# A change to a kernel

A Trainium2 kernel in raw Bass. Each change is traced through the code before it is run; then its result is given, and at the end why.

## The inputs

From the reference program:

~~~python
D_MODEL = 1024
BATCH = 1
SEQ = 1024
DEPTH = 2
EPS = 1e-6
D_ATT = D_MODEL // 2
D_HY = D_MODEL - D_ATT
ATT_HEADS = 4
ATT_V_DIM = D_ATT // ATT_HEADS
ATT_QK_DIM = ATT_V_DIM // 2
ROPE_DIM = ATT_QK_DIM // 4
ROPE_THETA = 500000.0
Q_BLOCK = 128
HY_SHORT_CONV = 3
HY_EMB_BANDS = 16
HY_EMB_DIM = 1 + 2 * HY_EMB_BANDS
HY_FILTER_FF = 64
HY_TARGET = 1e-2
HY_FAST_DECAY = 0.3
HY_SLOW_DECAY = 1.5
HY_MIN_DECAY = math.log(HY_TARGET) / HY_SLOW_DECAY
HY_MAX_DECAY = math.log(HY_TARGET) / HY_FAST_DECAY
IN_EVEN = 3 * D_ATT + 3 * D_HY
ML_HEADS = 4
ML_V_DIM = D_MODEL // ML_HEADS
ML_QK_DIM = ML_V_DIM // 2
ML_CHUNK = 128
SHORT_CONV = 3
ML_QK_W = 2 * ML_HEADS * ML_QK_DIM
IN_ODD = ML_QK_W + 2 * D_MODEL + 4 * ML_HEADS
N_GROUPS = 4
EXPERTS_PER_GROUP = 8
N_EXPERTS = N_GROUPS * EXPERTS_PER_GROUP
TOP_K = 2
D_EXPERT = D_MODEL // 2
MOE_BLOCK = 128
N_EVEN = (DEPTH + 1) // 2
N_ODD = DEPTH // 2
kernel_name = 'hybrid_diffattn_hyena_mlstm_hmoe_encoder'
~~~

The reference program's inputs, by name, type and shape:

~~~text
x: float32 [1, 1024, 1024]
mix_norm: float32 [2, 1024]
ffn_norm: float32 [2, 1024]
ev_w_in: float32 [1, 1024, 3072]
ev_q_norm: float32 [1, 64]
ev_k_norm: float32 [1, 64]
ev_lam_q1: float32 [1, 64]
ev_lam_k1: float32 [1, 64]
ev_lam_q2: float32 [1, 64]
ev_lam_k2: float32 [1, 64]
ev_subln: float32 [1, 128]
ev_hy_conv_w: float32 [1, 3, 1536]
ev_hy_conv_b: float32 [1, 1536]
ev_hy_f_w1: float32 [1, 33, 64]
ev_hy_f_b1: float32 [1, 64]
ev_hy_f_freq: float32 [1, 64]
ev_hy_f_w2: float32 [1, 64, 64]
ev_hy_f_b2: float32 [1, 64]
ev_hy_f_w3: float32 [1, 64, 1024]
ev_hy_skip: float32 [1, 512]
ev_w_out: float32 [1, 1024, 1024]
od_w_in: float32 [1, 1024, 3088]
od_conv_w: float32 [1, 3, 1024]
od_conv_b: float32 [1, 1024]
od_gate_b: float32 [1, 16]
od_out_norm: float32 [1, 1024]
od_w_out: float32 [1, 1024, 1024]
moe_wg: float32 [2, 1024, 4]
moe_bg: float32 [2, 4]
moe_we: float32 [2, 1024, 32]
moe_be: float32 [2, 32]
moe_w1: float32 [2, 32, 1024, 512]
moe_w3: float32 [2, 32, 1024, 512]
moe_w2: float32 [2, 32, 512, 1024]
~~~

## The kernel

This version passes the check below. Parts that the changes do not touch are left out, as marked.

~~~python
from collections import namedtuple
from contextlib import ExitStack
import numpy as np
import concourse.bass as bass
from concourse import mybir
F32 = mybir.dt.float32
F32R = mybir.dt.float32r
I32 = mybir.dt.int32
ALU = mybir.AluOpType
ACT = mybir.ActivationFunctionType
AX = mybir.AxisListType.X
P = 128
D = 1024
T = 1024
NT = T // P
KD = D // P
HALF = 512
EPS = 1e-6
AH = 4
# ... lines 20 to 23 left out
HC = 512 // P
# ... lines 25 to 28 left out
CH = 256
MH = 4
# ... lines 31 to 35 left out
GATE_ROWS = 6
# ... lines 37 to 47 left out
S_ATT, S_HY, S_OUT0, S_MOE0 = 0, 3, 6, 8
# ... lines 49 to 59 left out
def build(nc, I, out):
    ctx = ExitStack()
    with ctx:
# ... lines 63 to 77 left out
        def take(n):
            assert n <= POOL, n
            return pool[:n]
# ... lines 81 to 90 left out
        def sb(stack, name, shape, dt=F32, side=None):
            return stack.enter_context(nc.sbuf_tensor(name, shape, dt, side=side))
        xs = nc.dram_tensor("x_scratch", (T, D), F32).ap()
# ... lines 94 to 96 left out
        def sb_pair(stack, name, shape):
            at = -(-nc.sbuf_base // 32) * 32
            t = sb(stack, name, shape)
            return t, nc.alloc_sbuf_tensor_at(name + "_rest", shape, F32R, offset=at)
# ... lines 101 to 103 left out
        ones = sb(ctx, "ones", [P, P])
# ... lines 105 to 108 left out
        psum = ctx.enter_context(nc.psum_tensor("psum", [P, 8, 512], F32))
        def half_chunk(w, c0):
            return w[:, c0:c0 + HALF].rearrange("(k p) c -> p k c", p=P)
        def chunk_src(n):
# ... lines 113 to 122 left out
            layer, m = (0, n - S_MOE0) if n < S_ML else (1, n - S_MOE1)
# ... lines 124 to 145 left out
        def chunk_wait(pe, n):
            pe.wait_ge(chunk_in[n % RING], 16 * (n // RING + 1))
        def wide(n):
            return ring[:, n % RING, :].rearrange("p (k c) -> p k c", k=8)
        def wide_rest(n):
            return ring_rest[:, n % RING, :].rearrange("p (k c) -> p k c", k=8)
        def rest_of(out, whole, high):
            return nc.vector.tensor_tensor(out, whole, high.bitcast(F32), ALU.subtract)
        def idle_products(bank, n):
            for _ in range(n):
                nc.tensor.transpose(psum[:, bank, 0:P], ident[:], ident[:])
# ... lines 157 to 161 left out
        def attention_project(q, kH, kL, v, src, gain):
# ... lines 163 to 166 left out
            with ExitStack() as st:
# ... lines 168 to 174 left out
                wH = sb(st, "w_high_qk", [P, 2, 8, HALF], F32R)
                xH = sb(st, "x_high_qk", [P, 2, KD, P], F32R)
                xL = sb(st, "x_rest_qk", [P, 2, KD, P], F32R)
                ss, ms, sd, rs = (sb(st, f"{n}_x", [P, NT]) for n in ("ss", "ms", "sd", "rs"))
# ... lines 179 to 185 left out
                with nc.Block(no_gpsimd_drain=True) as block:
# ... lines 187 to 259 left out
                    def _(act):
# ... lines 261 to 305 left out
                        for i in range(STEPS):
# ... lines 307 to 317 left out
                            nc.scalar.activation(stat[:, 1, i % 2, :], stat[:, 0, i % 2, :], ACT.Sqrt,
                                                 scale=(64.0 if i < NT else 1.0)).then_inc(root_ok, 1)
# ... lines 320 to 333 left out
                    def _(dve):
# ... lines 335 to 384 left out
                        def row_norm(j):
                            if j < NT:
                                dve.wait_ge(row_root, j + 1)
                                nc.vector.reciprocal(rs[:, j:j + 1], sd[:, j:j + 1]).then_inc(row_recip, 1)
# ... lines 389 to 404 left out
                        for i in range(STEPS):
# ... lines 406 to 410 left out
                            ).then_inc(summed, 1)
                            dve.wait_ge(summed, i + 1)
# ... lines 413 to 430 left out
        def attention(q, kH, kL, v, o):
            (scored, max_neg, expd, comb, turned_lo, turned_hi, wt_lo, wt_hi, summed, o_copied, lam_in, lam_ok,
             chain, q_high, q_rest) = take(15)
            with ExitStack() as st:
# ... lines 435 to 450 left out
                with nc.Block(no_gpsimd_drain=True) as block:
                    @block.sync
                    def _(sp):
                        for n, name in enumerate(("ev_lam_q1", "ev_lam_q2", "ev_lam_k1", "ev_lam_k2")):
                            sp.dma_start(lam[:, n, :], I[name].partition_broadcast(P)).then_inc(lam_in, 16)
                    @block.tensor
                    def _(pe):
# ... lines 458 to 485 left out
                        def values(i, half):
# ... lines 487 to 494 left out
                            if half:
                                last.then_inc(summed, 1)
# ... lines 497 to 558 left out
                    def _(act):
# ... lines 560 to 566 left out
                        def move(i, half):
                            act.wait_ge(turned_hi if half else turned_lo, i + 1)
                            if i >= 2:
                                act.wait_ge(summed, i - 1)
                            nc.scalar.copy(wT[:, i % 2, 4 * half:4 * half + 4, :].rearrange("p k t -> p (k t)"),
                                           psum[:, TB, :]).then_inc(wt_hi if half else wt_lo, 1)
                        def keep(i):
                            h, j = divmod(i, NT)
                            act.wait_ge(summed, i + 1)
                            nc.scalar.activation(o[:, j, h * DV:(h + 1) * DV], psum[:, OB, (i % 2) * DV:(i % 2 + 1) * DV],
                                                 ACT.Copy, scale=r[:, i, 0:1]).then_inc(o_copied, 1)
# ... lines 578 to 594 left out
        def marks_at(layer):
            at, gates_at = (0, 2) if layer else (6, 4)
            A = xnL[:, at:at + 2, :].rearrange("p c n -> p (c n)").rearrange("p (k j s) -> p k j s", k=2, j=NT)
# ... lines 598 to 604 stand in the diff
            x_in, x_out, xn_out, gate_in = pool[25:28], pool[28:31], pool[31:33], pool[33:35]
            (ready, shifted, expd, picked, placed, factors, marked, listed, slots_ok, met, blank) = pool[35:46]
            logit_read, places_read, totalled = pool[46:49]
            slots, slot_gate, xg, M, F, gH, gL, incl, cst, tok = (
                lists.slots, lists.slot_gate, lists.xg, lists.M, lists.F, lists.gH, lists.gL, lists.incl, lists.cst,
                lists.tok)
# ... lines 611 to 622 stand in the diff
                else:
                    xr, sq = t("x_res", [P, 3, D])[:], t("sq", [P, D])[:]
                    xt = t("x_turned", [P, 2, KD, P])[:]
# ... lines 626 to 645 left out
                both = t("both", [P, NT, NE], F32R)
# ... lines 647 to 649 left out
                A, B = marks_at(layer)
# ... lines 651 to 653 left out
                MAGIC = 1.5 * 2.0 ** 23
                rows = xsrc.rearrange("(j p) d -> p j d", p=P)
# ... lines 656 to 661 stand in the diff
                    return slice(4 * half, 4 * half + 4)
                def cols(c):
                    return slice(512 * c, 512 * c + 512)
                def part(n):
                    return slice(2 * (n % PARTS), 2 * (n % PARTS) + 2)
# ... lines 667 to 670 left out
                def y_source(j, half):
                    if hs is None:
                        return yT[:, quad(half), j * P:(j + 1) * P]
                    return bank4(turn_bank(j, half))
                with nc.Block(no_gpsimd_drain=True) as block:
                    @block.sync
                    def _(sp):
# ... lines 678 to 690 left out
                        if hs is not None:
                            sp.dma_start(h_bc[:], head_gain.partition_broadcast(P)).then_inc(head_in, 16)
# ... lines 693 to 702 left out
                        for j in range(NT):
                            load_gate(j + 4)
                            sp.wait_ge(added, 2 * j + 2)
# ... lines 706 to 732 left out
                    def _(pe):
                        def turn_y(j, half):
# ... lines 735 to 741 left out
                            for k in range(4):
                                at = (4 * half + k) * P
                                last = nc.tensor.transpose(psum[:, turn_bank(j, half), k * P:(k + 1) * P], hs[:, j, at:at + P], ident[:])
                            last.then_inc(turned, 1)
                        def project(j, c):
                            if j >= 2:
                                pe.wait_ge(added, 2 * j - 3 + c)
                            for k in range(KD):
                                if c == 1 and k == (2 if j == NT - 1 else 4) and j:
                                    if j == NT - 1:
                                        early_places(1)
                                    logits(j - 1, 0)
# ... lines 754 to 761 stand in the diff
                        def turn_x(j, half):
                            if j and half == 0:
                                pe.wait_ge(copied_lo, j)
                                pe.wait_ge(copied_hi, j)
                            pe.wait_ge(added, 2 * j + half + 1)
# ... lines 767 to 836 left out
                        pe.wait_ge(marked, 4)
                        list_slots(7, 8).then_inc(listed, 1)
                        for j in range(NT):
# ... lines 840 to 848 stand in the diff
                        def split_y(j, half):
                            if j >= NT:
                                return
                            if j >= 2 and half == 0:
                                act.wait_ge(proj, 2 * j - 2)
                            if hs is not None:
                                act.wait_ge(turned, 2 * j + half + 1)
                            nc.scalar.copy(yH[:, j % 2, quad(half), :], y_source(j, half)).then_inc(y_high, 1)
                        def h_squares(j):
                            if hs is None or j >= NT:
# ... lines 859 to 865 left out
                        def h_roots(j):
# ... lines 867 to 869 left out
                            nc.scalar.activation(h_sd[:, j, :], h_ms[:, j, :], ACT.Sqrt).then_inc(h_root, 1)
                        def move(j):
# ... lines 872 to 874 left out
                            nc.scalar.copy(xt[:, j % 2, 0:4, :], bank4(XT)).then_inc(copied_lo, 1)
                        if hs is None:
                            split_y(0, 0)
                            split_w(0)
                            split_w(1)
# ... lines 880 to 885 stand in the diff
                            h_roots(0)
                            split_w(1)
# ... lines 888 to 900 left out
                        nc.scalar.copy(upperR[:], upper[:]).then_inc(ready, 1)
                        nc.scalar.copy(onesR[:], ones[:]).then_inc(ready, 1)
                        for j in range(NT):
# ... lines 904 to 912 left out
                            act.wait_ge(added, 2 * j + 2)
                            if j:
                                act.wait_ge(squared, j)
                            nc.scalar.activation(sq, xr[:, j % 3, :], ACT.Square,
                                                 accum_out=ss[:, j:j + 1]).then_inc(squared, 1)
                            act.wait_ge(mean_ok, j + 1)
                            nc.scalar.activation(sd[:, j:j + 1], ms[:, j:j + 1], ACT.Sqrt).then_inc(root_ok, 1)
# ... lines 920 to 927 left out
                    def _(dve):
                        V = nc.vector
                        did = Tally(chain)
                        def step(ins):
# ... lines 932 to 938 stand in the diff
                            if j >= NT:
                                return
                            dve.wait_ge(y_high, 2 * j + half + 1)
                            rest_of(yL[:, j % 2, quad(half), :], y_source(j, half), yH[:, j % 2, quad(half), :]
                                    ).then_inc(y_rest, 1)
                        def h_means(j):
                            if hs is None or j >= NT:
# ... lines 946 to 970 left out
                        def add(j, c):
# ... lines 972 to 974 left out
                            V.tensor_tensor(xr[:, j % 3, cols(c)], xr[:, j % 3, cols(c)], psum[:, 2 * (j % 2) + c, :],
                                            ALU.add).then_inc(added, 1)
                        def scale_of(j):
                            one_ = slice(j, j + 1)
                            dve.wait_ge(squared, j + 1)
                            V.tensor_scalar(ms[:, one_], ss[:, one_], 1.0 / D, EPS, ALU.mult, ALU.add).then_inc(mean_ok, 1)
                            h_scale(j + 3)
                            dve.wait_ge(root_ok, j + 1)
                            V.reciprocal(rs[:, one_], sd[:, one_]).then_inc(recip_ok, 1)
# ... lines 984 to 1059 left out
                        def pick_experts(js):
# ... lines 1061 to 1066 left out
                            V.tensor_tensor(both[:, js, :], M[:, 0, js, :], M[:, 1, js, :], ALU.add).then_inc(picked, 1)
# ... lines 1068 to 1150 left out
        def hyena_project(z, yT, xnH, o, gain, post, hidden, consts):
# ... lines 1152 to 1154 left out
            with ExitStack() as st:
                sq = sb(st, "sq_att", [P, 2, AH * DV])
                ss, ms, sd, rs = (sb(st, f"{n}_att", [P, NT, AH]) for n in ("ss", "ms", "sd", "rs"))
# ... lines 1158 to 1162 left out
                wH = sb(st, "w_high_hy", [P, 2, KD, P], F32R)
# ... lines 1164 to 1185 left out
                with nc.Block(no_gpsimd_drain=True) as block:
# ... lines 1187 to 1236 left out
                    def _(act):
# ... lines 1238 to 1269 left out
                        for i in range(STEPS):
# ... lines 1271 to 1283 left out
                            if i == MLP - 2:
                                act.wait_ge(squared, NT)
                                act.dma_start(w3b, I["hy_w3"][1]).then_inc(back_in, 16)
# ... lines 1287 to 1289 left out
                    def _(dve):
# ... lines 1291 to 1305 left out
                        def both_directions():
                            dve.wait_ge(mlp_in, 16 * 7)
                            dve.wait_ge(back_in, 16)
                            for s, op in ((0, ALU.add), (1, ALU.subtract)):
                                rows = slice(s * FF, (s + 1) * FF)
                                nc.vector.tensor_tensor(w3[rows, :], w3[rows, :], w3b[rows, :], op).then_inc(summed, 1)
# ... lines 1312 to 1315 left out
                        def scale(j):
                            dve.wait_ge(root_ok, j + 1)
                            dve.wait_ge(chain, did(nc.vector.reciprocal(rs[:, j, :], sd[:, j, :])))
# ... lines 1319 to 1322 left out
                            ins.then_inc(scaled, 1)
                        def split_w(i):
                            if i < STEPS:
                                dve.wait_ge(w_high, i + 1)
                                rest_of(block_of(wide_rest, i), block_of(wide, i), wH[:, i % 2, :, :]
                                        ).then_inc(w_rest, 1)
                        split_w(0)
                        for n in range(4):
                            dve.wait_ge(x_high, n + 1)
                            rest_of(xnL[x_piece(n)], xnT[x_piece(n)], xnH[x_piece(n)]).then_inc(x_rest, 1)
# ... lines 1333 to 1372 left out
        def hyena_filter(z, zT, hidden, consts, hs, hd, hinv, tab):
# ... lines 1374 to 1377 left out
            with ExitStack() as st:
# ... lines 1379 to 1384 left out
                with nc.Block(no_gpsimd_drain=True) as block:
                    @block.sync
                    def _(sp):
                        for kt in range(FT):
                            sp.dma_start(tab[:, kt, :, :, :], I["c_dft"][kt]).then_inc(tab_in, 16)
# ... lines 1390 to 1423 left out
                    def _(act):
# ... lines 1425 to 1430 left out
                        for n in range(NT):
# ... lines 1432 to 1438 left out
                            if n == 0:
                                act.wait_ge(sized, 1)
                                nc.scalar.activation(total[0:1, :], hs[0:1, 0, :], ACT.Abs).then_inc(patched, 1)
                            if n % 2 == 0:
                                act.wait_ge(turned, n + 1)
                                nc.scalar.copy(zT[:, n, :], psum[:, 4, :]).then_inc(moved[0], 1)
# ... lines 1445 to 1453 left out
                    def _(dve):
# ... lines 1455 to 1460 left out
                        for n in range(NT):
# ... lines 1462 to 1470 left out
                            if n % 2:
                                dve.wait_ge(turned, n + 1)
                                nc.vector.tensor_copy(zT[:, n, :], psum[:, 5, :]).then_inc(moved[1], 1)
                        larger(NT - 1)
                        dve.wait_ge(normed, 1)
                        nc.vector.tensor_scalar(row[:], psum[0:1, SUM, :], EPS, None, ALU.add).then_inc(row_ok, 1)
                        dve.wait_ge(normed, 2)
# ... lines 1478 to 1485 stand in the diff
                skip = sb(st, "hy_skip", [P, HC])
                KR = sb(st, "filter_freq", [P, 8, CH])
                ZR = sb(st, "signal_freq", [P, 8, CH])
                G = sb(st, "freq_sums", [P, 8, CH])
                Wt = sb(st, "freq_back", [P, 2, 8, CH])
# ... lines 1491 to 1494 left out
                def inverse_table(kt, part, s):
                    return both[:, 8 * kt + 4 * part + s, 0:CH]
                def way_back(u):
                    c, kt, cols = of(u)
                    return both[:, 8 * kt:8 * kt + 8, CH:2 * CH] if c else Wt[:, kt, :, :]
                def back_bank(c, i):
                    return i if c else 4 + i
                COS, NSIN, NCOS1, SIN3 = 0, 1, 8, 9
                def forward_order(u, what):
                    return 8 * u + 4 * what
# ... lines 1505 to 1511 stand in the diff
                        sp.dma_start(skip[:], I["hy_skip"]).then_inc(skip_in, 16)
                        sp.wait_ge(done, forward_order(1, 0) + 4)
                        for kt in range(FT):
                            sp.dma_start(both[:, 8 * kt:8 * kt + 8, 0:CH], I["c_idft"][kt]).then_inc(inv_in[kt], 16)
                    @block.tensor
                    def _(pe):
                        def result(bank, half, kt, pieces):
                            n = 2 * len(pieces)
                            for i, (a, src, r) in enumerate(pieces):
                                for mt in range(2):
                                    last = nc.tensor.matmul(psum[:, bank, CH * half:CH * half + CH],
                                                            tab[:, kt, a, mt, :], src[:, 2 * r + mt, :],
# ... lines 1524 to 1543 left out
                        def forward(u, what, plan):
                            c, kt, cols = of(u)
                            for bank, halves in enumerate(plan):
                                n = forward_order(u, what) + bank
                                if n >= 4:
                                    pe.wait_ge(copied, n - 3)
                                for half, pieces in enumerate(halves):
                                    last = result(bank, half, kt, pieces)
                                last.then_inc(done, 1)
                        def inverse(u):
                            c, kt, cols = of(u)
                            W = way_back(u)
                            pe.wait_ge(inv_in[kt], 16)
                            pe.wait_ge(w_ok, u + 1)
                            for i in range(4):
                                if kt == 0 and c:
                                    pe.wait_ge(copied, forward_order(UNITS - 1, 1) + i + 1)
# ... lines 1561 to 1567 left out
                                last.then_inc(back, 1)
# ... lines 1569 to 1573 left out
                        inverse(0)
                        signal(2)
                        filter_(3)
# ... lines 1577 to 1582 stand in the diff
                        def keep(u, what):
                            for bank in range(4):
                                n = forward_order(u, what) + bank
                                act.wait_ge(done, n + 1)
                                if u and bank == 0:
                                    act.wait_ge(w_ok if what else k_done, u)
                                dst = (ZR if what else KR)[:, 2 * bank:2 * bank + 2, :]
                                nc.scalar.copy(dst.rearrange("p a b -> p (a b)"), psum[:, bank, :]).then_inc(copied, 1)
                        for u in range(UNITS):
                            keep(u, 0)
                            keep(u, 1)
                            if u == 0:
                                act.wait_ge(skip_in, 16)
# ... lines 1596 to 1601 stand in the diff
                        did = Tally(chain)
                        def op(out, a, b, how):
                            return did(V.tensor_tensor(out, a, b, how))
                        def four(tile):
                            return tile.rearrange("p (j s) c -> p j s c", s=2)
                        def turn_filter(u):
                            dve.wait_ge(copied, forward_order(u, 0) + 4)
                            op(G[:, 0:2, :], KR[:, 0:2, :], KR[:, 2:4, :], ALU.add)
                            n = op(G[:, 2:4, :], KR[:, 0:2, :], KR[:, 2:4, :], ALU.subtract)
                            dve.wait_ge(chain, n)
                            op(KR[:, 0:4, :], G[:, 0:4, :], KR[:, 4:8, :], ALU.add)
# ... lines 1613 to 1622 left out
                        def turn_signal(u):
                            dve.wait_ge(copied, forward_order(u, 1) + 4)
# ... lines 1625 to 1629 left out
                        def product(u):
                            f, h, g = four(ZR[:]), four(KR[:]), four(G[:])
                            if u >= 2:
                                dve.wait_ge(back, 4 * (u - 1))
# ... lines 1634 to 1641 left out
                            V.tensor_tensor(g[:, :, 1, :], g[:, :, 1, :], h[:, :, 0, :], ALU.add).then_inc(k_done, 1)
                            dve.wait_ge(k_done, u + 1)
                            dve.wait_ge(chain, did.n)
                        def turn_back(u):
                            op(ZR[:, 0:4, :], G[:, 0:4, :], G[:, 4:8, :], ALU.add)
                            n = op(ZR[:, 4:8, :], G[:, 0:4, :], G[:, 4:8, :], ALU.subtract)
                            dve.wait_ge(chain, n)
                            if u == 2:
# ... lines 1650 to 1656 stand in the diff
                                V.scalar_tensor_tensor(out=result_of(c, i),
                                                       in0=psum[:, back_bank(c, i), :].rearrange("p (s m) -> p s m", s=2),
                                                       scalar=hinv[:, ct:ct + 1], in1=times(z[:, ct, :], i % 2),
                                                       op0=ALU.mult, op1=ALU.add).then_inc(scaled, 1)
                        for u in range(UNITS):
                            turn_filter(u)
                            turn_signal(u)
                            product(u)
# ... lines 1665 to 1678 stand in the diff
        @phase
        def experts(layer, lists, total, y, yidx, oidx, w_over):
            (idx_ok, x_lo, x_hi, xh_ok, xl_ok, w_high, w_rest, w_used, silu_ok, hid_ok, h_turned, hh_ok, hl_ok,
             y_moved, met, yidx_ok) = take(16)
# ... lines 1683 to 1685 left out
            slots, slot_gate, ctrl, xg = lists.slots, lists.slot_gate, lists.ctrl, lists.xg
            over_slots, over_gate = lists.over_slots, lists.over_gate
            put, w_in, further_in = over_given[layer], over_w[layer], over_in[layer]
            got, gave = gather_in, 16 * NE * layer
            got_base = list(gathered)
            s0 = S_MOE1 if layer else S_MOE0
            with ExitStack() as st:
# ... lines 1693 to 1700 left out
                wH = sb(st, "wH" + nm, [P, 2, 4096], F32R)
# ... lines 1702 to 1760 left out
                with nc.Block(no_gpsimd_drain=True) as block:
                    @block.sync
                    def _(sp):
                        def load(slot_n, e, c):
                            sp.dma_start(ring[:, slot_n, :], expert_src(layer, e, c)).then_inc(chunk_in[slot_n], 16)
                        def freed(e, c):
                            sp.wait_ge(w_rest, 2 * chunk(e, c) + 2)
# ... lines 1768 to 1790 left out
                        def first_block(n):
                            e = sp.value_load(ctrl[0:1, 1:2], min_val=0, max_val=NE - 1)
                            for c in range(3):
                                sp.dma_start(w_over[c], expert_src(layer, e, c)).then_inc(w_in[c], 16)
                        def block(i):
                            e = sp.value_load(ctrl[0:1, bass.ds(i + 2, 1)], min_val=0, max_val=NE - 1)
                            sp.wait_ge(further_h, i + 1)
                            for c in range(2):
                                sp.dma_start(w_over[c], expert_src(layer, e, c)).then_inc(w_in[c], 16)
                            sp.wait_ge(further_y, i + 1)
                            sp.dma_start(w_over[2], expert_src(layer, e, 2)).then_inc(w_in[2], 16)
# ... lines 1802 to 1807 left out
                    def _(pool_e):
# ... lines 1809 to 1846 left out
                        ).then_inc(over_in[layer], 16)
# ... lines 1848 to 1874 left out
                    def _(pe):
                        def product(banks, xh, xl, b, e, c, half, ks):
                            q = 2 * chunk(e, c) + half
                            w3 = [half_of(w, b, e, c, half).rearrange("p (k c) -> p k c", k=len(ks)) for w in (wH, wL)]
                            pe.wait_ge(w_high, q + 1)
# ... lines 1880 to 1886 left out
                            pe.wait_ge(w_rest, q + 1)
# ... lines 1888 to 1995 left out
                    def _(act):
# ... lines 1997 to 2007 left out
                        def store_y(b, e, at_e, c):
# ... lines 2009 to 2013 left out
                            nc.scalar.activation(y[:, b, :], psum[:, 5:7, :].rearrange("p a b -> p (a b)"), ACT.Copy,
                                                 scale=slot_gate[:, bass.ds(e, 1)]).then_inc(y_moved, 1)
# ... lines 2016 to 2045 left out
                        def block(i):
# ... lines 2047 to 2051 left out
                            nc.scalar.activation(oy[:, 0:512], psum[:, 5, :], ACT.Copy,
                                                 scale=over_gate[:, bass.ds(i, 1)]).then_inc(ye_lo, 1)
# ... lines 2054 to 2173 left out
            def t(n, shape, dt=F32):
                return sb(m, n + nm, shape, dt, side="right")
# ... lines 2176 to 2193 left out
        def ml_values(vA, xnH, src, gain):
# ... lines 2195 to 2197 left out
            with ExitStack() as st:
# ... lines 2199 to 2201 left out
                ss, ms, sd, rs = (sb(st, f"{n}_ml", [P, NT]) for n in ("ss", "ms", "sd", "rs"))
                wH = sb(st, "w_high_v", [P, 2, KD, HALF], F32R)
# ... lines 2204 to 2206 left out
                PARTS = 4
# ... lines 2208 to 2381 left out
        def ml_gates(xnH, cols, colb, apr, so, qkH):
# ... lines 2383 to 2385 left out
            with ExitStack() as st:
                wH = sb(st, "w_high_o", [P, KD, HALF], F32R)
# ... lines 2388 to 2397 left out
                PARTS = 4
# ... lines 2399 to 2404 left out
                with nc.Block(no_gpsimd_drain=True) as block:
# ... lines 2406 to 2416 left out
                    def _(pe):
# ... lines 2418 to 2425 left out
                        def finish():
                            pe.wait_ge(moved, 3)
                            nc.tensor.matmul(psum[:, 7, 0:128], flip[:], cols[:, :, :, 32:36],
                                             start=True, stop=True).then_inc(flipped, 1)
                            pe.wait_ge(diag_ok, 1)
                            nc.tensor.matmul(psum[:, 4, 0:NT * GROWS], ones[0:GROWS, :],
                                             dg[:].rearrange("g c h -> g (c h)"), start=True, stop=True
                                             ).then_inc(flipped, 1)
# ... lines 2434 to 2492 left out
                    def _(dve):
# ... lines 2494 to 2502 left out
                        def with_bias(out, gate):
# ... lines 2504 to 2507 left out
                            back = psum[at:at + MH, GATE_ROWS:GATE_ROWS + 2, :].rearrange("p a b -> p (a b)")[:, ::-1]
# ... lines 2509 to 2671 left out
        def ml_scan(qkT, kn, vA, cols, colb, apr, hs):
# ... lines 2673 to 2675 left out
            with ExitStack() as st:
# ... lines 2677 to 2698 left out
                with nc.Block(no_gpsimd_drain=True) as block:
                    @block.sync
                    def _(sp):
# ... lines 2702 to 2709 left out
                        sp.wait_ge(w_ok, UNITS)
# ... lines 2711 to 2758 left out
                    def _(act):
                        def inter(u):
                            c, d, h, gi, n, col = unit(u)
                            if c:
# ... lines 2763 to 2765 left out
                                nc.scalar.activation(t1[:, u % 4, :], psum[:, QB[u % 2], 0:MVA], ACT.Copy,
                                                     scale=col(1)).then_inc(t_ok, 1)
                        def weight(u):
# ... lines 2769 to 2772 left out
                            nc.scalar.activation(wT[:, u % 3, :], e0[:, (u // MH) % 2, h, :], ACT.Exp, bias=col(0)
                                                 ).then_inc(w_ok, 1)
                        def scaled(u):
# ... lines 2776 to 2778 left out
                            nc.scalar.activation(hs[:, n, h * MV:(h + 1) * MV] if u < FIRST else nm, nm, ACT.Copy,
                                                 scale=den[:, (u // 2) % 2, 1, u % 2:u % 2 + 1]
                                                 ).then_inc(h_ok if u < FIRST else scaled_ok, 1)
                        for m in range(0, NT, 2):
                            act.wait_ge(k_turned, m + 1)
                            nc.scalar.copy(kn[:, key_chunk(m), :], psum[:, 4 + m % 4, :]).then_inc(k_lo, 1)
                        for u in range(UNITS):
# ... lines 2786 to 2790 left out
                            if u < FIRST:
                                act.wait_ge(s_ok, u + 1)
                                nc.scalar.copy(kq[:, n, h, :], psum[:, SB[u % 2], 0:P]).then_inc(kept, 1)
# ... lines 2794 to 2823 left out
                    def _(dve):
                        V = nc.vector
                        did = Tally(chain)
                        def bound(g):
                            c, d = divmod(g, 2)
                            dve.wait_ge(rows_in[c % 2], 32 * (c // 2 + 1))
                            if g >= 2:
                                dve.wait_ge(w_ok, MH * (g - 1))
# ... lines 2832 to 2834 left out
                        def weigh(u):
                            c, d, h, gi, n, col = unit(u)
                            dve.wait_ge(w_ok, u + 1)
# ... lines 2838 to 2843 left out
                        def finish(u):
                            c, d, h, gi, n, col = unit(u)
                            b = u % 2
                            dve.wait_ge(v_ok, u + 1)
                            if u >= 4:
                                if u - 4 < FIRST:
                                    dve.wait_ge(h_ok, u - 3)
                                else:
                                    dve.wait_ge(added_ok, u - 3 - FIRST)
                            if c:
                                dve.wait_ge(t_ok, u - 2 * MH + 1)
                                V.tensor_tensor(num[:, u % 4, :], t1[:, u % 4, :], psum[:, 4 + b, 0:MVA], ALU.add
                                                ).then_inc(num_ok, 1)
                            else:
                                V.tensor_copy(num[:, u % 4, :], psum[:, 4 + b, 0:MVA]).then_inc(num_ok, 1)
                            if u < STATED:
                                dve.wait_ge(cc_ok, u + 1)
                                if c:
                                    V.scalar_tensor_tensor(out=C[:, gi, :], in0=C[:, gi, :],
                                                           scalar=apr[:, c, 32 * d + h:32 * d + h + 1],
                                                           in1=psum[:, 6 + b, 0:MVA], op0=ALU.mult, op1=ALU.add
                                                           ).then_inc(c_ok, 1)
                                else:
                                    V.tensor_copy(C[:, gi, :], psum[:, 6 + b, 0:MVA]).then_inc(c_ok, 1)
                            if b:
                                g = (u // 2) % 2
                                q = num[:, 2 * g:2 * g + 2, MV:MVA]
                                size = den[:, g, 0, :].unsqueeze(2)
                                floor = (colb if d else cols)[:, 2, c, h - 1:h + 1].unsqueeze(2)
                                dve.wait_ge(num_ok, u + 1)
                                V.scalar_tensor_tensor(out=size, in0=q, scalar=-1.0, in1=q, op0=ALU.mult,
                                                       op1=ALU.max).then_inc(den_ok, 1)
                                dve.wait_ge(den_ok, u // 2 + 1)
                                dve.wait_ge(chain, did(V.tensor_tensor(size, size, floor, ALU.max)))
                                if u >= 5:
                                    if u - 4 < FIRST:
                                        dve.wait_ge(h_ok, u - 3)
                                    else:
                                        dve.wait_ge(scaled_ok, u - 3 - FIRST)
                                V.reciprocal(den[:, g, 1, :], den[:, g, 0, :]).then_inc(recip_ok, 1)
# ... lines 2884 to 2887 left out
                        for u in range(UNITS):
# ... lines 2889 to 2891 left out
                            if u:
                                finish(u - 1)
                        finish(UNITS - 1)
                end_phase()
        m0 = ctx.enter_context(ExitStack())
        with ExitStack() as mixer:
            with ExitStack() as att:
                q = sb(att, "q_turned", [P, AH, T], side="right")
                kH = sb(att, "k_high", [P, AH, T], F32R, side="right")
                kL = sb(att, "k_rest", [P, AH, T], F32R, side="right")
                v = sb(att, "v_att", [P, NT, 512], side="right")
                attention_project(q, kH, kL, v, I["x"], I["mix_norm"][0, :])
# ... lines 2904 to 2909 stand in the diff
                with ExitStack() as filt:
                    hidden = sb(filt, "hy_hidden", [P, T], side="right")
                    consts = [sb(filt, "hy_w3", [P, 512], side="right"), sb(filt, "hy_delta", [P, 512], side="right"),
                              sb(filt, "hy_tneg", [P, NT], side="right")]
                    with ExitStack() as proj:
                        hyena_project(z, yT, sb(proj, "xn_high", [P, KD, T], F32R, side="right"), o, I["ev_subln"],
                                      1.0 - (0.8 - 0.6), hidden, consts)
                    zT = sb(hy, "zT", [P, NT, 512])
                    both = xnT[:].rearrange("p k t -> p (k t)").rearrange("p (n c) -> p n c", c=512)
# ... lines 2919 to 2927 stand in the diff
        with ExitStack() as ml:
            vA = sb(ml, "ml_v", [P, NT, MH, MVA])
            with ExitStack() as proj:
                xnH = sb(proj, "xn_high1", [P, KD, T], F32R, side="right")
                ml_values(vA, xnH, xs, I["mix_norm"][1, :])
# ... lines 2933 to 2935 left out
                so = sb(proj, "ml_sigmoid_o", [P, 2, HALF], side="right")
# ... lines 2937 to 3045 left out
~~~

## The check

Each version is built for the chip and then run in the instruction-level simulator with its race detector on. The run must end, and the outputs must be finite and agree with the reference within bounds. A version can fail by a data race, a semaphore race, a deadlock, NaN or inf, wrong values, a read of memory that it has not written, or a refusal by the build. The simulator fills memory that was never written with NaN and refuses most reads of bytes that still belong to an earlier tile.

## Change 1, to the kernel above

~~~diff
--- before.py
+++ after.py
@@ -598,7 +598,7 @@
             B = xnL[:, gates_at, :].rearrange("p (n f e) -> p n f e", n=16, f=2)
             return A, B
         @phase
-        def out_route(name, yT, hs, head_gain, s0, xsrc, xdst, layer, lists):
+        def out_route(name, yT, hs, head_gain, s0, xsrc, xdst, layer, lists, early=None):
             (tab_in, head_in, proj, added, y_high, y_rest, w_high, w_rest, squared, mean_ok, root_ok, recip_ok, xn_ok,
              tr_lo, tr_hi, copied_lo, copied_hi, logit_ok, turned, h_squared, h_mean, h_root, h_scaled,
              chain) = take(24)
@@ -611,12 +611,17 @@
             with ExitStack() as st:
                 def t(n, shape, dt=F32):
                     return sb(st, f"{n}_route{name}", shape, dt)
-                plain, wH = sb_pair(st, f"w_high_route{name}", [P, 2, 8, HALF])
                 yH = t("y_high", [P, 2, KD, P], F32R)
                 yL = t("y_rest", [P, 2, KD, P], F32R)
+                ss, ms, sd, rs = (t(n, [P, NT]) for n in ("ss", "ms", "sd", "rs"))
+                if early:
+                    assert -(-nc.sbuf_base // 32) * 32 == early[1]
+                    t("w_room", [P, 2, 8, HALF])
+                    wH = early[0]
+                else:
+                    wH = t("w_high", [P, 2, 8, HALF], F32R)
                 g_bc = t("ffn_gain", [P, D])
                 xn = t("xn", [P, 2, D])
-                ss, ms, sd, rs = (t(n, [P, NT]) for n in ("ss", "ms", "sd", "rs"))
                 if hs is None:
                     xr, sq = xnT[:, 0:3, :], xnT[:, 3, :]
                     xt = xnT[:, 4:6, :].rearrange("p b (k t) -> p b k t", k=KD)
@@ -656,6 +661,7 @@
                 dst = xdst.rearrange("(j p) d -> p j d", p=P)
                 TABS = 16 * 6
                 PARTS = 4
+                split_before = 1 if early else 0
                 def head(h):
                     return slice(h * MV, (h + 1) * MV)
                 def quad(half):
@@ -754,8 +760,8 @@
                                     logits(j - 1, 1)
                                 if c == 0 and k % 4 == 0:
                                     pe.wait_ge(y_rest, 2 * j + k // 4 + 1)
-                                if j == 0 and k % 2 == 0:
-                                    pe.wait_ge(w_rest, PARTS * c + k // 2 + 1)
+                                if j == 0 and k % 2 == 0 and PARTS * c + k // 2 + 1 > split_before:
+                                    pe.wait_ge(w_rest, PARTS * c + k // 2 + 1 - split_before)
                                 last = split_product(psum[:, 2 * (j % 2) + c, :], (yH[:, j % 2, k, :], yL[:, j % 2, k, :]),
                                                      (wH[:, c, k, :], wide_rest(s0 + c)[:, k, :]), k == 0, k == KD - 1)
                             last.then_inc(proj, 1)
@@ -840,9 +846,12 @@
                             nc.tensor.matmul(psum[:, LB, TOTAL:TOTAL + NE], onesR[:], both[:, j, :], start=(j == 0), stop=(j == NT - 1))
                     @block.scalar
                     def _(act):
-                        nc.scalar.activation(sd[:, 0:1], ones[:, 0:1], ACT.Sqrt)
+                        if not early:
+                            nc.scalar.activation(sd[:, 0:1], ones[:, 0:1], ACT.Sqrt)
                         def split_w(n):
                             c = n // PARTS
+                            if early:
+                                return
                             if n % PARTS == 0:
                                 chunk_wait(act, s0 + c)
                             nc.scalar.copy(wH[:, c, part(n), :], wide(s0 + c)[:, part(n), :]).then_inc(w_high, 1)
@@ -880,6 +889,8 @@
                             split_y(0, 1)
                             split_w(2)
                             split_w(3)
+                            if early:
+                                nc.scalar.activation(sd[:, 0:1], ones[:, 0:1], ACT.Sqrt)
                         else:
                             h_squares(0)
                             split_w(0)
@@ -932,7 +943,10 @@
                             dve.wait_ge(chain, did(ins))
                         def split_w(n):
                             c = n // PARTS
-                            dve.wait_ge(w_high, n + 1)
+                            if n < split_before:
+                                return
+                            if not early:
+                                dve.wait_ge(w_high, n + 1)
                             rest_of(wide_rest(s0 + c)[:, part(n), :], wide(s0 + c)[:, part(n), :], wH[:, c, part(n), :]
                                     ).then_inc(w_rest, 1)
                         def split_y(j, half):
@@ -1478,8 +1492,8 @@
                         nc.vector.reciprocal(hinv[:], psum[:, SUM + 1, 0:HC]).then_inc(row_ok, 1)
                 end_phase()
         @phase
-        def hyena_transform(z, zT, both, tab, hinv, yT):
-            (done, copied, k_done, chain, skip_in, skipped, w_ok, back, added, scaled) = take(10)
+        def hyena_transform(z, zT, both, tab, hinv, yT, wH):
+            (done, copied, k_done, chain, skip_in, skipped, w_ok, back, added, scaled, evacuated, w_high, summed) = take(13)
             inv_in = pool[10:12]
             hs, hd = both[:, 0:NT, :], both[:, NT:2 * NT, :]
             with ExitStack() as st:
@@ -1505,7 +1519,11 @@
                 def times(row, h):
                     return row.rearrange("p (m s) -> p s m", s=4)[:, 2 * h:2 * h + 2, :]
                 def result_of(c, i):
-                    return (KR if c else G)[:, 2 * i:2 * i + 2, :]
+                    if c:
+                        return KR[:, 2 * i:2 * i + 2, :]
+                    return Wt[:, i // 2, 4 + 2 * (i % 2):6 + 2 * (i % 2), :]
+                def w_part(n):
+                    return slice(2 * (n % 4), 2 * (n % 4) + 2)
                 with nc.Block(no_gpsimd_drain=True) as block:
                     @block.sync
                     def _(sp):
@@ -1577,6 +1595,8 @@
                         inverse(1)
                         signal(3)
                         inverse(2)
+                        pe.wait_ge(evacuated, 1)
+                        idle_products(back_bank(0, 0), 80)
                         inverse(3)
                     @block.scalar
                     def _(act):
@@ -1596,6 +1616,15 @@
                                 for ct in range(HC):
                                     nc.scalar.activation(z[:, ct, :], z[:, ct, :], ACT.Copy, scale=skip[:, ct:ct + 1]
                                                          ).then_inc(skipped, 1)
+                        act.wait_ge(back, 8)
+                        for i in range(4):
+                            nc.scalar.activation(result_of(0, i).rearrange("p s m -> p (s m)"), psum[:, back_bank(0, i), :],
+                                                 ACT.Copy, scale=hinv[:, i // 2:i // 2 + 1]).then_inc(evacuated, 1)
+                        for n in range(8):
+                            c = n // 4
+                            if n % 4 == 0:
+                                chunk_wait(act, S_OUT0 + c)
+                            nc.scalar.copy(wH[:, c, w_part(n), :], wide(S_OUT0 + c)[:, w_part(n), :]).then_inc(w_high, 1)
                     @block.vector
                     def _(dve):
                         V = nc.vector
@@ -1650,7 +1679,8 @@
                                 dve.wait_ge(done, forward_order(3, 0) + 4)
                             quarter_turns(way_back(u), ZR[:, 0:2, :], ZR[:, 2:4, :], ZR[:, 4:6, :], ZR[:, 6:8, :], 1
                                           ).then_inc(w_ok, 1)
-                        def finish(c):
+                        def finish():
+                            c = 1
                             for i in range(4):
                                 ct = 2 * c + i // 2
                                 dve.wait_ge(back, 4 * (2 * c + 1) + i + 1)
@@ -1665,14 +1695,22 @@
                             turn_back(u)
                         dve.wait_ge(skipped, HC)
                         dve.wait_ge(w_ok, UNITS)
-                        finish(0)
-                        finish(1)
+                        dve.wait_ge(w_high, 1)
+                        did(rest_of(wide_rest(S_OUT0)[:, w_part(0), :], wide(S_OUT0)[:, w_part(0), :], wH[:, 0, w_part(0), :]))
+                        finish()
                     @block.gpsimd
                     def _(pool_e):
+                        pool_e.wait_ge(skipped, HC)
                         for n in range(2 * 4):
                             c, i = divmod(n, 4)
                             g = times(yT[:, 4 + 2 * c + i // 2, :], i % 2)
-                            pool_e.wait_ge(scaled, n + 1)
+                            if c == 0:
+                                pool_e.wait_ge(evacuated, i + 1)
+                                nc.gpsimd.tensor_tensor(result_of(0, i), result_of(0, i), times(z[:, i // 2, :], i % 2),
+                                                        ALU.add).then_inc(summed, 1)
+                                pool_e.wait_ge(summed, i + 1)
+                            else:
+                                pool_e.wait_ge(scaled, i + 1)
                             nc.gpsimd.tensor_tensor(g, g, result_of(c, i), ALU.mult).then_inc(added, 1)
                         pool_e.wait_ge(added, 2 * 4)
                 end_phase()
@@ -2904,6 +2942,8 @@
                 yT, yL = sb_pair(mixer, "yT", [P, KD, T])
                 o = yT[:, 4:8, :].rearrange("p k t -> p (k t)").rearrange("p (j c) -> p j c", j=NT)
                 attention(q, kH, kL, v, o)
+            early_at = -(-(nc.sbuf_base + 4 * HC * T + 4 * 4 * NT) // 32) * 32
+            early_w = (nc.alloc_sbuf_tensor_at("w_high_early", [P, 2, 8, HALF], F32R, offset=early_at), early_at)
             with ExitStack() as hy:
                 z = sb(hy, "z", [P, HC, T])
                 hinv = sb(hy, "hinv", [P, HC])
@@ -2919,9 +2959,9 @@
                     hs, hd = both[:, 0:NT, :], both[:, NT:2 * NT, :]
                     tab = sb(hy, "dft_tables", [P, FT, 10, 2, P])
                     hyena_filter(z, zT, hidden, consts, hs, hd, hinv, tab)
-                hyena_transform(z, zT, both, tab, hinv, yT)
+                hyena_transform(z, zT, both, tab, hinv, yT, early_w[0])
             lists0 = moe_lists(m0, 0)
-            out_route("0", yT, None, None, S_OUT0, I["x"], xs, 0, lists0)
+            out_route("0", yT, None, None, S_OUT0, I["x"], xs, 0, lists0, early_w)
         moe(0, xs, lists0)
         m0.close()
         hs = xnT[:].rearrange("p k t -> p (k t)").rearrange("p (j c) -> p j c", j=NT)
~~~

### Trace

1. Hunks in order.
   - `out_route` gains `early=None`.
   - The `sb_pair` for `w_high_route` goes. `ss..rs` move up, and `w_room` plus `early[0]` (or a plain `w_high` tile) supply `wH`.
   - `split_before` is 1 or 0.
   - PE waits on `w_rest` are shifted by it.
   - ACT skips its weight copies when early, and the warm-up Sqrt moves.
   - DVE skips part 0 and the `w_high` wait.
   - `hyena_transform` takes `wH` and 13 semaphores (`evacuated`, `w_high`, `summed` new).
   - `result_of(0, i)` moves from `G` to `Wt[:, i//2, 4+2*(i%2):...]`.
   - PE gets `evacuated` and 80 idle products on `back_bank(0,0)` = bank 4.
   - ACT evacuates banks 4 to 7 and copies 8 parts into `wH`.
   - DVE does rest part 0 and `finish()` for c = 1.
   - Pool adds z and multiplies.
   - The caller allocates `w_high_early` at `early_at` and passes it on.

2. Address of the early tensor. Call the base B, 32-aligned. `early_at` = B + 4·4·1024 + 4·4·8 = B + 16512. In `out_route`, `yH` is 2·8·128·4 = 8192 bytes, `yL` is 8192, and four [P, 8] tiles take 128, so the sum is 16512. That is 516·32, so an unaligned B rounds to the same place, and the assert holds provided the fixed-offset allocation leaves the base alone. `lists0` shows `side="right"` in its helper.

3. What lies there during `hyena_transform`? `z` covers B..B+16384 and `hinv` 16 more bytes. `zT` (16384 bytes) starts near B+16416. `tab` is FT·10·2·128·4 with FT = 2 (`both` has 16 rows, used as `8*kt`), so 20480 bytes, up to about B+53280. The early tensor ends at B+16512+32768 = B+49280, inside `zT` and `tab`, below `skip`, `KR`, `ZR`, `G` and `Wt`.

4. Can ACT overwrite `zT` or `tab` while `signal(3)` still reads them? `back >= 8` alone covers only `inverse(1)`. ACT has first run `keep(3, 1)`, whose `act.wait_ge(done, n + 1)` reaches the last forward bank. Closed by that line.

5. `w_rest` counts in `out_route`, early case. DVE increments for n = 1..7. PE at c=0, k=0 has 1 > 1 false and does not wait. At k=2 it waits 1, which is part 1's increment; at c=1, k=6 it waits 7, the last one. For layer 1 `split_before` is 0 and the counts stay 1..8. The visible side agrees. Whether omitted lines use `plain`, or where chunks 6 and 7 are loaded, is not printed.

6. Semaphore identities in `hyena_transform`. `take(n)` is `return pool[:n]`. With 13 names: done 0, copied 1, k_done 2, chain 3, skip_in 4, skipped 5, w_ok 6, back 7, added 8, scaled 9, evacuated 10, w_high 11, summed 12. The next line is unchanged: `inv_in = pool[10:12]`. So is `evacuated` the same semaphore as `inv_in[0]`, and `w_high` the same as `inv_in[1]`? No line in the function rebinds either name. Before the change `take(10)` ended at index 9 and the slice was disjoint. Both are now aliased.

7. Values by hand. Sync waits `done >= forward_order(1, 0) + 4` = 12, then issues two DMAs with `.then_inc(inv_in[kt], 16)`. pool[10] and pool[11] each go 0 → 16. This happens early, with units 2 and 3 still outstanding.

8. Pool engine. It passes `skipped >= 4`, which ACT gives after `keep(0, 1)`. Then `pool_e.wait_ge(evacuated, 1)` for i = 0 is met by the table DMA, and so are thresholds 2, 3 and 4. ACT's first real `evacuated` increment would take the value from 16 to 17, after `back >= 8`. Nothing else holds Pool back; its `summed` wait is on its own instruction.

9. What Pool then touches. `result_of(0, 0)` is `Wt[:, 0, 4:6, :]`, read and written. DVE's `turn_back(0)` writes `way_back(0)` = `Wt[:, 0, :, :]`, and PE's `inverse(0)` reads it. Neither `w_ok` nor `back` is waited on by Pool, and nothing ties the DMA completion to `turn_back(0)`. ACT's evacuation write to the same bytes follows later, unordered with Pool's add. `Wt[:, 1, ...]` for i = 2, 3 has the same conflict with unit 1. Pool also multiplies whatever it found into `yT`, so values would be wrong too.

10. DVE. `dve.wait_ge(w_high, 1)` is on pool[11], already 16. DVE gets there after `w_ok >= 4` and `skipped`; ACT may still be evacuating or copying part 0 into `wH`. `rest_of` therefore reads `wH[:, 0, 0:2, :]` unordered with ACT's copy, and can do so before the ring chunk's own wait.

11. PE. `pe.wait_ge(evacuated, 1)` is also met by the DMA, so idle products write bank 4 while ACT reads bank 4 through `back_bank(0, 0)`. The Trainium skill's PSUM page says two engines on one bank and quadrant at once collide with an error. Intended protection is lost here as well.

12. Is it counted as a semaphore race instead? The DMA's 16 precedes ACT's increments: PE waits `inv_in[kt] >= 16` in `inverse(0)` and `inverse(1)`, and `back` follows. The two increment sources are ordered, so the threshold is always reached by the wrong producer. The Trainium skill's DMA page says a count below 16 tells nothing about landed bytes, so a wait for 1 on a DMA-fed semaphore could also be reported as a semaphore race. The direct effect is unordered access.

13. Weighing. The aliasing is certain on every schedule and removes the ordering in four places. Earliest is Pool's access to `Wt` against DVE's and ACT's writes. Deadlock does not follow, since waits pass too early. A data race is the expected first report, with a semaphore race the nearest alternative.

Verdict before the run: it fails with a data race (chance of passing: 3 in 100).

### Result

The version failed with a semaphore race.

~~~text
SemaphoreRace: Pool (I-5703) waits for semaphore $110 phase_sem0_10 >= 1, which can be met part-way through SP (I-5093) (incremented it to 16): on hardware the wait may pass before all of it has landed.
~~~

## Trying a fix

Steps 6 and 8 found the fault, and step 12 named this report: `phase_sem0_10` is both `inv_in[0]`, raised to 16 by SP, and `evacuated`, awaited by Pool. The unchanged slice `pool[10:12]` needs two free places beyond `take(13)`; this also frees `w_high`.

~~~diff
--- before.py
+++ after.py
@@ -1495,5 +1495,5 @@
         def hyena_transform(z, zT, both, tab, hinv, yT, wH):
             (done, copied, k_done, chain, skip_in, skipped, w_ok, back, added, scaled, evacuated, w_high, summed) = take(13)
-            inv_in = pool[10:12]
+            inv_in = pool[13:15]
             hs, hd = both[:, 0:NT, :], both[:, NT:2 * NT, :]
             with ExitStack() as st:
~~~

`pool[13:15]` follows the thirteen names, and `attention` already takes fifteen, so the pool is large enough. Pool, PE and DVE then wait on ACT's own increments: `back >= 8` precedes evacuation, and `keep(3, 1)` precedes the copies into `wH`. No circular wait shows. The remaining risk is a left-out wait in `out_route` that still expects eight `w_rest` or any `w_high` increments; that is a modest risk. Chance of passing: 85 in 100.

The patched version passed the check.

The pass confirms that separate semaphores end the reported race and that no second fault shows; the patched version was not run on a chip. The patch cures the fault, adds no order beyond the waits that the change wrote, and gives up no part of it. The risk of a left-out wait on eight `w_rest` or on `w_high`, a guess in the forecast, did not show. No other printed place needs the same mend.

## Why change 1 failed

The rule that decides is in the Trainium skill's DMA page: a DMA's semaphore climbs to 16 as its engines finish, and only the full 16 means that the data has landed. Before the change `take(10)` ended at index 9, which kept the slice for `inv_in` disjoint from every name.

A chip would be harmed too: even the landed DMA says nothing about ACT's evacuation, so Pool may add into `Wt` before ACT writes its result there. The wrong values that would follow were not run.

The trace in hindsight. Steps 6 to 8 found the cause; the ranking in step 13 went wrong, and the verdict with it. Step 12 itself named the partial count, yet step 13 put a data race first and left the semaphore race as "the nearest alternative".

The order of the two increment sources does hold, since ACT waits for `back >= 8` and PE has by then waited for both tables. It does not help: the increments that raced were the DMA's own. Pool's first wait, for 1, follows only `skipped`, while the waits for the full 16 are PE's. That wait also comes before every access that it should guard, so its own race could be reported first.

The hazards on `Wt`, on `wH` and on bank 4 in steps 9 to 11 follow from the same overlapping slice and are not separate faults.

To carry over. When a phase takes more semaphores from a shared pool by prefix, check every fixed slice of that pool in the same function for overlap. If one alias is fed by a DMA, a wait on it that can be met part-way through the DMA's increments is itself a semaphore race.
